# A change to a kernel

A Trainium2 kernel in raw Bass. Each change is traced through the code before it is run; then its result is given, and at the end why.

## The inputs

From the reference program:

~~~python
D_MODEL = 1024
BATCH = 1
SEQ = 1024
DEPTH = 1
DEC_BATCH = 8
DEC_SEQ = 4
PAST_LEN = 1024
PAGE_SIZE = 128
HEAD_DIM = 64
A_HEADS = 8
A_KV_HEADS = 2
A_GROUP = A_HEADS // A_KV_HEADS
IDX_HEADS = 8
IDX_DIM = 64
TOPK_MAX = 256
B_HEADS = 4
N_GROUPS = 3
DILATED_GROUPS = ((128, 1), (512, 4), (2048, 16))
MEM_TOKENS = 256
MEM_HEADS = 4
D_FF = ((8 * D_MODEL // 3 + 255) // 256) * 256
ROPE_THETA = 10000.0
RMS_EPS = 1e-6
BLOCK_Q = 128
A_Q = A_HEADS * HEAD_DIM
A_KV = A_KV_HEADS * HEAD_DIM
IDX_Q = IDX_HEADS * IDX_DIM
B_W = B_HEADS * HEAD_DIM
MEM_W = MEM_HEADS * HEAD_DIM
IN_SPLITS = (A_Q, A_KV, A_KV, IDX_Q, IDX_DIM, IDX_HEADS) + (B_W,) * (3 * N_GROUPS) + (D_MODEL, D_MODEL)
D_IN = sum(IN_SPLITS)
SPLIT_OFFSETS = tuple(int(c) for c in np.cumsum(IN_SPLITS)[:-1])
ATTN_SCALE = HEAD_DIM ** -0.5
IDX_SCALE = (IDX_HEADS * IDX_DIM) ** -0.5
kernel_name = "hybrid_dsa_dilated_gated_decoder_step"
~~~

The reference program's inputs, by name, type and shape:

~~~text
x_prompt: float32 [1, 1024, 1024]
x_sample: float32 [8, 4, 1024]
mem_prompt: float32 [1, 256, 1024]
cache_attn_kv: float32 [1, 80, 128, 2, 2, 64]
cache_idx_k: float32 [1, 80, 128, 64]
cache_win1_kv: float32 [1, 8, 128, 2, 4, 64]
cache_win2_kv: float32 [1, 8, 512, 2, 4, 64]
cache_win3_kv: float32 [1, 8, 1024, 2, 4, 64]
cache_mem_kv: float32 [1, 8, 256, 2, 4, 64]
page_table: int32 [8, 8]
g_mix: float32 [1, 1024]
w_in: float32 [1, 1024, 5704]
w_br_a: float32 [1, 512, 1024]
w_br_b: float32 [1, 256, 1024]
w_out: float32 [1, 1024, 1024]
g_mem: float32 [1, 1024]
w_mem_q: float32 [1, 1024, 256]
w_mem_kv: float32 [1, 1024, 512]
w_mem_o: float32 [1, 256, 1024]
g_ffn: float32 [1, 1024]
w_ffn_in: float32 [1, 1024, 5632]
w_ffn_out: float32 [1, 2816, 1024]
g_final: float32 [1024]
~~~

## The kernel

This version passes the check below. Parts that the changes do not touch are left out, as marked.

~~~python
import numpy as np
import concourse.bass as bass
from concourse import mybir
from contextlib import ExitStack
F32 = mybir.dt.float32
F32R = mybir.dt.float32r
I32 = mybir.dt.int32
ALU = mybir.AluOpType
ACT = mybir.ActivationFunctionType
AX = mybir.AxisListType.X
P = 128
D = 1024
KC = D // P
# ... lines 14 to 49 left out
COLS = PROJ + GATES
RAW = 2
# ... lines 52 to 83 left out
def constants():
    c = {}
    c["ident"] = np.eye(P, dtype=np.float32)
    half = HD // 2
# ... lines 88 to 117 left out
def alloc(nc, ctx):
    def sb(name, shape, dt=F32):
        return ctx.enter_context(nc.sbuf_tensor(name, shape, dt))
    def ps(name, shape, dt=F32):
        return ctx.enter_context(nc.psum_tensor(name, shape, dt))
    handles = []
    def sem(name):
        handles.append(nc.alloc_semaphore(name))
        return handles[-1]
    ctx.callback(lambda: (nc.clear_and_free_semaphores(handles), nc.all_engine_barrier()))
    return sb, ps, sem
def project_and_select(nc, d, sel, spare):
    ctx = ExitStack()
    with ctx:
        sb, ps, sem = alloc(nc, ctx)
        n_all = [sb(f"n_{x}", [P, KC * T + TP - T], F32R) for x in ("hi", "lo")]
        n_hi, n_lo = [x[:, 0:KC * T].rearrange("p (k t) -> p k t", t=T) for x in n_all]
        w_raw = sb("w_raw", [P, RAW, 4, 384])
        w_hi = sb("w_hi", [P, 2, KC, 384], F32R)
        w_lo = sb("w_lo", [P, 2, KC, 384], F32R)
# ... lines 138 to 140 left out
        ident = sb("ident1", [P, P])
# ... lines 142 to 179 left out
        s_const = sem("s_const")
        s_x = [sem(f"s_x{u}") for u in range(2)]
        s_raw = [sem(f"s_raw{u}") for u in range(RAW)]
        s_whi = sem("s_whi")
        s_wlo = sem("s_wlo")
# ... lines 185 to 193 left out
        s_z = sem("s_z")
# ... lines 195 to 222 left out
        s_new = sem("s_new")
# ... lines 224 to 263 left out
        def stores(s):
            n, i, third = STEPS[s]
            kind, c0, ncol, _ = COLS[n]
# ... lines 267 to 311 left out
        with nc.Block() as block:
# ... lines 313 to 593 left out
            def _(pool):
# ... lines 595 to 625 left out
                pool.wait_ge(s_const, 16 * 6)
# ... lines 627 to 666 left out
            def _(dve):
# ... lines 668 to 672 left out
                def mean(i):
                    r0, r = rows(i)
                    dve.wait_ge(s_ssq, i + 1)
                    dve.tensor_scalar(stat[0:r, i, 2:3], stat[0:r, i, 0:1], 1.0 / D, EPS, ALU.mult, ALU.add).then_inc(s_mean, 1)
# ... lines 677 to 690 left out
                dve.wait_ge(s_const, 16 * 6)
# ... lines 692 to 754 left out
                for u, (g, b) in enumerate(WIN_UNITS):
# ... lines 756 to 760 left out
                    if u == 6:
                        dve.wait_ge(s_new, 16 * 11)
# ... lines 763 to 777 left out
                dve.tensor_tensor(st[:, 5, :], st[:, 7, 0:1].broadcast_to([P, 3]), st[:, 2, :], ALU.subtract).then_inc(s_diff, 1)
# ... lines 779 to 792 left out
            def _(pe):
# ... lines 794 to 802 left out
                def project(s):
                    n, i, third = STEPS[s]
                    w = COLS[n][2]
                    if s == FIRST_STEP[n]:
                        pe.wait_ge(s_whi, 2 * n + 2)
                        pe.wait_ge(s_wlo, 2 * n + 2)
# ... lines 809 to 825 left out
                    m.then_inc(s_z, 1)
# ... lines 827 to 837 left out
                pe.wait_ge(s_const, 16 * 6)
# ... lines 839 to 943 left out
                for s in range(FIRST_STEP[NIDX], len(STEPS)):
# ... lines 945 to 966 left out
                        turn_logits()
                    if s == PROBS_AT:
                        turn_probs()
                    for u in READ_AT.get(s, []):
# ... lines 971 to 977 stand in the diff
    return (g == 0 and u > 0) or (g == 1 and u % 2 == 1)
def block_rows(ap, g, u):
    dil = GROUPS[g][1]
    v = ap[0:SEQ, :].rearrange("(j r) c -> r j c", r=dil)
    if dil == 1:
        return [(0, v[0, u * P:(u + 1) * P, :])]
# ... lines 984 to 990 stand in the diff
        ident = sb("ident2", [P, P])
        masks = sb("masks2", [P, 3 * P])
        b_row = sb("b_row", [P, BR, ZB])
        qk_t = sb("qk_t", [P, 3, 4, P])
        ob_row = sb("ob_row", [P, OR, OBW])
        probs = sb("probs", [P, 3, 1024])
        probs_t = sb("probs_t", [P, 2, 1024])
        p_s = ps("p_s", [P, 2, 1024])
# ... lines 999 to 1007 stand in the diff
        s_sm = sem("w_sm")
        s_exp = sem("w_exp")
        s_pt = sem("w_pt")
        s_ptA = sem("w_ptA")
        s_ptD = sem("w_ptD")
        s_pv = sem("w_pv")
        s_oev = sem("w_oev")
        s_ob = [sem(f"w_ob{u}") for u in range(OR)]
# ... lines 1016 to 1020 left out
            return BH * (2 * P if has_prev(*B_JOBS[j]) else P)
        second = [sum(width(k) > 512 for k in range(j + 1)) for j in range(NB_J)]
        pieces = [len(block_rows(d["z_b"][0], g, u)) for g, u in B_JOBS]
        loaded_b = [16 * sum(pieces[k] for k in range(j % BR, j + 1, BR)) for j in range(NB_J)]
        stored_b = [16 * sum(pieces[k] for k in range(j % OR, j + 1, OR)) for j in range(NB_J)]
# ... lines 1026 to 1044 stand in the diff
                    act.wait_ge(s_xt, j + 1)
                    if j >= 3:
                        act.wait_ge(s_qk, j - 1)
                    act.activation(qk_t[:, j % 3, :, :], p_x[:, :].rearrange("p (a c) -> p a c", c=P), ACT.Copy).then_inc(s_xev, 1)
                def exp(j):
                    act.wait_ge(s_sm, j + 1)
                    u, w = j % 3, width(j) // BH
                    for h in range(BH):
                        e = act.activation(probs[:, u, h * w:(h + 1) * w], probs[:, u, h * w:(h + 1) * w], ACT.Exp, scale=-1.0,
                                           bias=ob_row[:, j % OR, 256 + h:257 + h], accum_out=ob_row[:, j % OR, 260 + h:261 + h])
                    e.then_inc(s_exp, 1)
                def take_probs(j):
                    act.wait_ge(s_pt, j + 1)
                    if j >= 2:
                        act.wait_ge(s_pv, j - 1)
                    act.activation(probs_t[:, j % 2, 0:512], p_t[:, 0, 0:512], ACT.Copy).then_inc(s_ptA, 1)
                def take_block(j):
                    g, u = B_JOBS[j]
                    act.wait_ge(s_pv, j + 1)
                    act.activation(ob_row[:, j % OR, 0:256], p_o[:, 0:256], ACT.Copy).then_inc(s_oev, 1)
                    act.wait_ge(s_oev, j + 1)
                    act.wait_ge(s_exp, j + 1)
                    for p0, dst in block_rows(d["o_b"][g], g, u):
                        act.dma_start(dst, ob_row[p0:p0 + dst.shape[0], j % OR, :]).then_inc(s_ob[j % OR], 16)
# ... lines 1069 to 1078 left out
            def _(dve):
                def soft(j):
# ... lines 1081 to 1085 left out
                    if j >= OR:
                        dve.wait_ge(s_ob[j % OR], stored_b[j - OR])
                    w = width(j) // BH
                    m0 = 2 * P if a == 2 else (0 if has_prev(a, b) else P)
                    for h in range(BH):
                        c = h % 2 * 512 + h // 2 * w
                        t = dve.tensor_tensor_reduce(out=probs[:, u, h * w:(h + 1) * w], in0=p_s[:, j % 2, c:c + w],
                                                     in1=masks[:, m0:m0 + w], scale=-ATT_SCALE, scalar=3.0e38,
                                                     op0=ALU.add, op1=ALU.min, accum_out=ob_row[:, j % OR, 256 + h:257 + h])
                    t.then_inc(s_sm, 1)
                def take_probs(j):
                    w = width(j)
                    if w <= 512:
                        return
                    dve.wait_ge(s_pt, j + 1)
# ... lines 1101 to 1110 stand in the diff
            def _(pe):
                def turn(j):
                    if j:
                        pe.wait_ge(s_xev, j)
                    pe.wait_ge(s_brow[j % BR], loaded_b[j])
                    for c in range(4):
                        m = pe.transpose(p_x[:, c * P:(c + 1) * P], b_row[:, j % BR, c * P:(c + 1) * P], ident[:, :])
# ... lines 1118 to 1132 left out
                def turn_probs(j):
                    pe.wait_ge(s_exp, j + 1)
                    if j:
                        pe.wait_ge(s_ptA, j)
                        if second[j - 1]:
                            pe.wait_ge(s_ptD, second[j - 1])
# ... lines 1139 to 1151 stand in the diff
                        for n, v in enumerate(slots):
                            m = pe.matmul(p_o[:, h * HD:(h + 1) * HD], probs_t[:, j % 2, c * P:(c + 1) * P],
# ... lines 1154 to 1160 stand in the diff
                    if it < NB_J:
                        logits(it)
                    if 0 <= it - 2 < NB_J:
                        turn_probs(it - 2)
                    if 0 <= it - 3 < NB_J:
# ... lines 1166 to 1170 left out
MAX_AT = {m: x for x, m in enumerate(MAXES)}
AUX = [[] for _ in range(NU + 6)]
def fill_aux():
# ... lines 1174 to 1177 left out
    for i in range(NT):
# ... lines 1179 to 1187 left out
        for x, job in enumerate(jobs):
# ... lines 1189 to 1198 left out
TURN_AT = {t: n for n, t in enumerate(TURN_ORDER)}
TAKEN_A = [sum(t[0] in TURN_KINDS_A for t in TURN_ORDER[:n + 1]) for n in range(len(TURN_ORDER))]
TAKEN_D = [sum(t[0] in TURN_KINDS_D for t in TURN_ORDER[:n + 1]) for n in range(len(TURN_ORDER))]
def attend_sparse(nc, d, sel, oa, kv_pages):
    ctx = ExitStack()
    with ctx:
        sb, ps, sem = alloc(nc, ctx)
        ident = sb("ident_a", [P, P])
# ... lines 1207 to 1227 left out
        p_o = ps("pa_o", [P, 2, 512])
        p_m = ps("pa_m", [P, 2, 512])
        p_t = ps("pa_t", [P, 2, 512])
        s_const = sem("a_const")
# ... lines 1232 to 1248 left out
        s_pv = sem("a_pv")
# ... lines 1250 to 1259 left out
        with nc.Block() as block:
            @block.sync
            def _(sp):
                def load_tile(i):
                    if i >= 2:
                        sp.wait_ge(s_turn, TURN_AT[("k", i - 2, 0)] + 1)
                    rows = d["z_a"][i * P:(i + 1) * P, :]
                    queries = rows[:, 0:512].rearrange("p (h e) -> p h e", h=AH)
                    keys = rows[:, 512:640].rearrange("p (g e) -> p g e", g=AKV)
                    for c in range(2):
                        sp.dma_start(a_q[:, i % 2, :, c, :], queries).then_inc(s_row[i % 2], 16)
                        sp.dma_start(a_k[:, i % 2, :, c, :], keys).then_inc(s_row[i % 2], 16)
                    sp.dma_start(v_ext[:, i, :, 0:HD], rows[:, 640:768].rearrange("p (g e) -> p g e", g=AKV)).then_inc(s_v[i % 2], 16)
                def load_page(q):
                    pg = sp.value_load(pages[0:1, q:q + 1], min_val=0, max_val=d["n_phys"] - 1)
                    sp.dma_start(kv_pages[:, q // NPG, q % NPG, :], d["cache_attn_kv"][bass.ds(pg, 1), :, :].rearrange("a p c -> (a p) c")).then_inc(s_kv, 16)
                sp.dma_start(cur[:, :], d["att_mask"][:, P:2 * P]).then_inc(s_const, 16)
                sp.dma_start(ident[:, :], d["ident"]).then_inc(s_const, 16)
                load_tile(0)
                load_tile(1)
                sp.dma_start(pages[:, :], d["page_table"].rearrange("b j -> (b j)").unsqueeze(0)).then_inc(s_pages, 16)
                sp.wait_ge(s_pages, 16)
                for i in range(2, NT):
                    load_tile(i)
                    for q in range(PAGED * NPG * (i - 2) // (NT - 2), PAGED * NPG * (i - 1) // (NT - 2)):
                        load_page(q)
                sp.wait_ge(s_kv, 16 * PAGED * NPG)
            @block.scalar
            def _(act):
                def take(t):
                    kind, i, c = t
# ... lines 1291 to 1312 left out
                def exp(k):
                    act.wait_ge(s_sc, k + 1)
                    if k >= 4:
                        act.wait_ge(s_pv, k - 3)
                    act.activation(e_t[:, k % 4, :], p_s[:, k % 2, :], ACT.Exp, scale=ATT_SCALE).then_inc(s_exp, 1)
                def take_out(n):
                    act.wait_ge(s_pv, last_of(n) + 1)
                    if n >= 2:
                        act.wait_ge(s_turn, TURN_AT[("t", n // 2 - 1, n % 2)] + 1)
                    act.activation(o_t[0:HD + 1, n % 2, :], p_o[0:HD + 1, n % 2, :], ACT.Copy).then_inc(s_oT, 1)
                act.wait_ge(s_const, 32)
# ... lines 1324 to 1336 left out
            def _(pool):
                def copy_hi(i, g):
                    pool.wait_ge(s_tA, TAKEN_A[TURN_AT[("q", i, g)]])
                    if i >= 3:
                        pool.wait_ge(s_sc, UNITS_TO[i - 2])
                    pool.tensor_copy(q_m[0:HD, i % 3, 4 * g:4 * g + 4, :], q_st[0:HD, i % 3, 4 * g:4 * g + 4, :]).then_inc(s_qm, 1)
                def keep_window(g, b):
                    dst = d["new_win_sample"][g]
                    keep = dst.shape[1] - DS
                    have = d["cache_win"][g].shape[1]
                    pool.dma_start(dst[b, 0:keep, :], d["cache_win"][g][b, have - keep:have, :]).then_inc(s_win, 16)
                pool.memset(v_ext[:, :, :, HD:HD + 1], 1.0)
                pool.memset(nm_row[:, :, 0:HD], 0.0).then_inc(s_set, 1)
                pool.wait_ge(s_set, 1)
                for g in range(3):
                    keep = d["new_win_sample"][g].shape[1] - DS
                    new = d["z_b"][g][SEQ:T, :].rearrange("(b t) c -> b t c", t=DS)
                    pool.dma_start(d["new_win_sample"][g][:, keep:keep + DS, :], new[:, :, 256:768]).then_inc(s_win, 16)
                for i in range(NT):
                    copy_hi(i, 0)
                    copy_hi(i, 1)
                    for x in range(3 * i, 3 * i + 3):
                        keep_window(x // DB, x % DB)
                pool.wait_ge(s_win, 16 * 3 * (DB + 1))
            @block.vector
            def _(dve):
                done = [0]
                def take(t):
                    kind, i, c = t
# ... lines 1366 to 1385 left out
                    if kind == "q":
                        lo = q_st[HD:P, i % 3, 4 * c:4 * c + 4, :]
                        dve.tensor_tensor(lo, src[HD:P, :, :], lo.bitcast(F32), ALU.subtract).then_inc(s_tD, 1)
                    elif kind == "k":
                        x = slice(i * P, (i + 1) * P)
                        dve.tensor_tensor(k_lo[0:HD, :, x], src[0:HD, 0:2, :], k_hi[0:HD, :, x].bitcast(F32), ALU.subtract).then_inc(s_tD, 1)
                    else:
                        x = slice(i * P, (i + 1) * P)
                        dve.tensor_tensor(oa[1][:, 2 * c:2 * c + 2, x], src[:, 0:2, :], oa[0][:, 2 * c:2 * c + 2, x].bitcast(F32),
                                          ALU.subtract).then_inc(s_tD, 1)
# ... lines 1396 to 1409 left out
                dve.wait_ge(s_const, 32)
# ... lines 1411 to 1421 left out
            def _(pe):
                def turn(t):
                    kind, i, c = t
# ... lines 1425 to 1457 left out
                def maxes(i, h):
# ... lines 1459 to 1462 left out
                    for c in range((i + 4) // 4):
# ... lines 1464 to 1467 left out
                        pe.matmul(p_m[:, x % 2, 0:w], q_st[:, i % 3, h, :], k_hi[:, h // 4, 512 * c:512 * c + w], start=True, stop=True).then_inc(s_mx, 1)
# ... lines 1469 to 1484 left out
                def values(k):
# ... lines 1486 to 1494 left out
                    pe.matmul(p_o[0:HD + 1, n % 2, :], v_ext[:, c, g, :], e_t[:, k % 4, :], start=(c == 0), stop=(c == i)).then_inc(s_pv, 1)
                pe.wait_ge(s_const, 32)
# ... lines 1497 to 1514 left out
def attend_sample_a(nc, d, sel, oa, ob, kv_pages, spare):
    ctx = ExitStack()
    with ctx:
        sb, ps, sem = alloc(nc, ctx)
        ident = sb("ident3", [P, P])
# ... lines 1520 to 1544 left out
        p_o = ps("p_o3", [P, 512])
        p_t = ps("p_t3", [P, 2, 512])
        s_const = sem("b_const")
# ... lines 1548 to 1562 left out
        s_kt = sem("b_kt")
        s_ktev = sem("b_ktev")
# ... lines 1565 to 1569 left out
        s_pv = sem("b_pv")
# ... lines 1571 to 1577 left out
        with nc.Block() as block:
            @block.sync
            def _(sp):
                sp.dma_start(ident[:, :], d["ident"]).then_inc(s_const, 16)
                sp.dma_start(hmask[:, :], d["head_mask"]).then_inc(s_const, 16)
                sp.dma_start(row_exp[:, :, :], d["row_exp"].rearrange("r (u c) -> r u c", u=2)).then_inc(s_const, 16)
                sp.dma_start(pages[:, :], d["page_table"].rearrange("b j -> (b j)").unsqueeze(0)).then_inc(s_pages, 16)
                for g in range(3):
                    sp.dma_start(cb[:, g, :, :], d["o_b"][g].rearrange("(i p) c -> p i c", p=P)).then_inc(s_cb, 16)
                sp.dma_start(q_row[:, :, :], d["z_qa"].rearrange("r c -> (r c)").rearrange("(u p e) -> p u e", u=2, e=HD)).then_inc(s_q, 16)
                new = d["z_a"][SEQ:T, :]
                sp.dma_start(k_new[:, :], new[:, 512:640]).then_inc(s_q, 16)
                sp.wait_ge(s_pad, 1)
                sp.dma_start(v_new[0:NS, :], new[:, 640:768]).then_inc(s_q, 16)
                sp.wait_ge(s_pages, 16)
                for q in range(PAGED * NPG, DB * NPG):
                    pg = sp.value_load(pages[0:1, q:q + 1], min_val=0, max_val=d["n_phys"] - 1)
                    b = q // NPG - PAGED
                    sp.dma_start(kv_late[:, b, q % NPG, :], d["cache_attn_kv"][bass.ds(pg, 1), :, :].rearrange("a p c -> (a p) c")).then_inc(s_kv[b], 16)
                os_rows = d["o_s"].rearrange("r c -> (r c)").rearrange("(u p e) -> u p e", u=2, e=HD)
                for u in range(2):
                    sp.wait_ge(s_oh, u + 1)
                    sp.dma_start(os_rows[u], o_half[:, u, 1, :]).then_inc(s_ost, 16)
                sp.wait_ge(s_ost, 32)
                sp.dma_start(o_row[:, :], d["o_s"]).then_inc(s_orow, 16)
            @block.scalar
            def _(act):
                act.activation(ob[0][:, :, SEQ:T], spare[:, 0:2 * NS].rearrange("p (c r) -> p c r", c=2), ACT.Copy).then_inc(s_obs, 1)
                act.wait_ge(s_diff, 1)
                act.activation(ex[:, :, :, :], ex[:, :, :, :], ACT.Exp).then_inc(s_ex, 1)
                act.wait_ge(s_qt, 1)
                act.activation(q_t[:, :, :], p_x[:, 0, 0:2 * P].rearrange("p (u c) -> p u c", u=2), ACT.Copy)
                act.activation(k_newt[:, :], p_x[:, 1, 0:NS], ACT.Copy).then_inc(s_qtev, 1)
                for b in range(DB):
                    act.wait_ge(s_kt, b + 1)
                    if b >= 2:
                        act.wait_ge(s_qk, b - 1)
                    act.activation(k_t[:, b % 2, :].rearrange("p (a c) -> p a c", a=2), p_x[:, :, :], ACT.Copy).then_inc(s_ktev, 1)
                    if b % 4 == 3:
                        u = b // 4
                        act.wait_ge(s_sm, u + 1)
                        act.activation(probs[:, 0:NKS], probs[:, 0:NKS], ACT.Exp, scale=-1.0, bias=st[:, u, 0:1],
                                       accum_out=st[:, u, 1:2]).then_inc(s_exp, 1)
                        for c in range(3):
                            w = min(4, 9 - 4 * c)
                            act.wait_ge(s_pt, 3 * u + c + 1)
                            act.activation(probs_t[:, 4 * c:4 * c + w, :], p_t[:, c % 2, 0:w * P].rearrange("p (a c) -> p a c", c=P),
                                           ACT.Copy).then_inc(s_ptev, 1)
                for i in range(NT):
                    act.wait_ge(s_ct, i + 1)
                    act.activation(ob[0][:, :, i * P:(i + 1) * P], p_t[:, i % 2, 0:256].rearrange("p (a c) -> p a c", a=2), ACT.Copy).then_inc(s_chi, 1)
                act.wait_ge(s_ot, 1)
                act.activation(oa[0][:, :, SEQ:T], p_n[:, 0:4 * NS].rearrange("p (a c) -> p a c", a=4), ACT.Copy).then_inc(s_ohi, 1)
            @block.gpsimd
            def _(pool):
                pool.memset(v_new[:, :], 0.0).then_inc(s_pad, 1)
                pool.memset(probs[:, NKS:9 * P], 0.0).then_inc(s_pad, 1)
            @block.vector
            def _(dve):
# ... lines 1637 to 1641 left out
                dve.wait_ge(s_const, 48)
# ... lines 1643 to 1671 left out
                def out(u):
# ... lines 1673 to 1675 left out
                    dve.wait_ge(s_pv, 4 * u + 4)
# ... lines 1677 to 1692 left out
                for i in range(NT):
                    dve.wait_ge(s_chi, i + 1)
                    dve.tensor_tensor(ob[1][:, :, i * P:(i + 1) * P], p_t[:, i % 2, 0:256].rearrange("p (a c) -> p a c", a=2),
                                      ob[0][:, :, i * P:(i + 1) * P].bitcast(F32), ALU.subtract).then_inc(s_clo, 1)
# ... lines 1697 to 1702 left out
            def _(pe):
                pe.wait_ge(s_const, 48)
# ... lines 1705 to 1712 left out
                def turn_keys(b):
                    if b >= PAGED:
                        pe.wait_ge(s_kv[b - PAGED], 16 * NPG)
                    if b:
                        pe.wait_ge(s_ktev, b)
# ... lines 1718 to 1721 left out
                    t.then_inc(s_kt, 1)
                def values(u):
                    for c in range(3):
# ... lines 1725 to 1727 left out
                        elif u:
# ... lines 1729 to 1735 left out
                    for b in range(4):
                        r = 32 * b
                        for k in range(9):
                            v = kv_of(4 * u + b)[:, k, P:2 * P] if k < NPG else v_new[:, :]
                            m = pe.matmul(p_o[r:r + 32, 0:P], probs_t[:, k, r:r + 32], v, start=(k == 0), stop=(k == 8))
                        m.then_inc(s_pv, 1)
                turn_keys(0)
                for b in range(DB):
# ... lines 1744 to 1753 left out
                    pe.wait_ge(s_ktev, b + 1)
# ... lines 1755 to 1771 left out
                        t = pe.transpose(p_t[:, i % 2, c * P:(c + 1) * P], ob_row[:, i, c * P:(c + 1) * P], ident[:, :])
                    t.then_inc(s_ct, 1)
                pe.wait_ge(s_orow, 16)
                pe.wait_ge(s_sm, 2)
# ... lines 1776 to 1857 stand in the diff
        self.s_sum, self.s_mean, self.s_root, self.s_col, self.s_wide, self.s_inv = (sem(f"{name}_{x}") for x in ("sum", "mn", "root", "col", "wide", "inv"))
    def tensor_sum(self, pe):
        for i in range(TILES):
            r = NS if i == NT else P
# ... lines 1862 to 1872 left out
    def vector(self, dve):
        dve.wait_ge(self.s_sum, 1)
        sums = self.p_sum[:, 0:2 * TILES].rearrange("p (i c) -> p i c", c=2)
        dve.tensor_scalar(self.st[:, 0, 0:NT], sums[:, 0:NT, 0], 1.0 / D, EPS, ALU.mult, ALU.add)
        dve.tensor_scalar(self.st[0:NS, 0, NT:TILES], sums[0:NS, NT:TILES, 0], 1.0 / D, EPS, ALU.mult, ALU.add).then_inc(self.s_mean, 1)
# ... lines 1878 to 1889 left out
def merge(nc, d, oa, ob, h_t, n, inv, w_first, gains):
    ctx = ExitStack()
    with ctx:
        sb, ps, sem = alloc(nc, ctx)
        ident = sb("ident6", [P, P])
        w_raw = sb("w_raw6", [P, 2, KC, P])
        w_hi = sb("w_hi6", [P, 2, KC, P], F32R)
        w_lo = sb("w_lo6", [P, 2, KC, P], F32R)
        gate = sb("gate6", [P, 3, 2, THIRD])
        x_in = [w_first[:, D * u:D * u + D] for u in range(2)]
# ... lines 1900 to 1902 left out
        p_y = ps("p_y6", [P, 2, 2, 512])
        p_x = ps("p_x6", [P, 2, 512])
        s_const = sem("e_const")
# ... lines 1906 to 1910 left out
        s_whi = sem("e_whi")
        s_wlo = sem("e_wlo")
# ... lines 1913 to 1927 left out
        with nc.Block() as block:
            @block.sync
            def _(sp):
                sp.dma_start(ident[:, :], d["ident"]).then_inc(s_const, 16)
                def load_w(m):
                    if m >= 2:
                        sp.wait_ge(s_whi, m - 1)
                        sp.wait_ge(s_wlo, m - 1)
                    if m < KC:
                        cols = slice(m * P, (m + 1) * P)
                        sp.dma_start(w_raw[:, m % 2, 0:4, :], d["w_br_a"][0, :, cols].rearrange("(k p) c -> p k c", p=P)).then_inc(s_w[m % 2], 16)
                        sp.dma_start(w_raw[:, m % 2, 4:6, :], d["w_br_b"][0, :, cols].rearrange("(k p) c -> p k c", p=P)).then_inc(s_w[m % 2], 16)
                    else:
                        cols = slice((m - KC) * P, (m - KC + 1) * P)
                        sp.dma_start(w_raw[:, m % 2, :, :], d["w_out"][0, :, cols].rearrange("(k p) c -> p k c", p=P)).then_inc(s_w[m % 2], 32)
# ... lines 1943 to 1967 left out
                for u in range(2):
                    sp.dma_start(w_first[:, D * u:D * u + D].rearrange("p (k c) -> p k c", k=4), wq[:, 4 * u:4 * u + 4, :]).then_inc(s_next, 16)
# ... lines 1970 to 1973 left out
            def _(act):
                def split_hi(m):
# ... lines 1976 to 1979 left out
                    act.activation(w_hi[:, m % 2, 0:k, :], w_raw[:, m % 2, 0:k, :], ACT.Copy).then_inc(s_whi, 1)
# ... lines 1981 to 2005 left out
            def _(pool):
                for q in range(3, NBR):
                    t = q % 3
                    pool.wait_ge(s_sq, q + 1)
                    if q >= 6:
                        pool.wait_ge(s_acc, q - 5)
                    a = acc[:, t * THIRD:(t + 1) * THIRD]
                    pool.tensor_tensor(a, a, sq[:, t, :], ALU.add).then_inc(s_acc, 1)
            @block.vector
            def _(dve):
                def split_lo(m):
                    dve.wait_ge(s_whi, m + 1)
                    k = 6 if m < KC else KC
                    dve.tensor_tensor(w_lo[:, m % 2, 0:k, :], w_raw[:, m % 2, 0:k, :], w_hi[:, m % 2, 0:k, :].bitcast(F32), ALU.subtract).then_inc(s_wlo, 1)
                def y_low(s):
                    m, t = steps[s]
                    dve.wait_ge(s_yhi, s + 1)
                    dve.tensor_tensor(n[1][:, m, t * THIRD:(t + 1) * THIRD], prod[:, s % 2, 0, :],
                                      n[0][:, m, t * THIRD:(t + 1) * THIRD].bitcast(F32), ALU.subtract).then_inc(s_ylo, 1)
# ... lines 2025 to 2053 left out
            def _(pe):
                pe.wait_ge(s_const, 16)
# ... lines 2056 to 2064 left out
                for s, (m, t) in enumerate(steps):
                    u = m % 2
                    if t == 0:
                        pe.wait_ge(s_whi, m + 1)
                        pe.wait_ge(s_wlo, m + 1)
# ... lines 2070 to 2085 left out
def attend_mem(nc, d, km_t, vm, h_t, n, inv_in, inv_out, w_first, gains):
    ctx = ExitStack()
    with ctx:
        sb, ps, sem = alloc(nc, ctx)
        ident = sb("ident7", [P, P])
        ones = sb("ones7", [P, 2])
        w_raw = w_first
        w_hi = sb("w_hi7", [P, 2 * D], F32R)
        w_lo = sb("w_lo7", [P, 2 * D], F32R)
# ... lines 2095 to 2114 left out
        p_o = ps("p_o7", [P, 512])
        p_x = ps("p_x7", [P, 512])
        s_const = sem("f_const")
        s_w = [sem(f"f_w{u}") for u in range(2)]
        s_whi = sem("f_whi")
        s_wlo = sem("f_wlo")
# ... lines 2121 to 2126 left out
        s_kt = sem("f_kt")
        s_ktev = sem("f_ktev")
# ... lines 2129 to 2148 left out
        s_pv = sem("f_pv")
# ... lines 2150 to 2158 left out
        s_hi = sem("f_hi")
        s_lo = sem("f_lo")
# ... lines 2161 to 2170 left out
        with nc.Block() as block:
            @block.sync
            def _(sp):
                sp.dma_start(ident[:, :], d["ident"]).then_inc(s_const, 16)
                sp.dma_start(ones[:, :], d["ones"][:, 0:2]).then_inc(s_const, 16)
                for b in range(DB):
                    if b >= 2:
                        sp.wait_ge(s_kt, b - 1)
                    src = d["cache_mem_kv"][b].rearrange("(a p) c -> p a c", p=P)
                    sp.dma_start(k_in[:, b % 2, :, :], src[:, :, 0:256]).then_inc(s_k[b % 2], 16)
                    sp.dma_start(v_s[:, b, :, :], src[:, :, 256:512]).then_inc(s_v, 16)
                sp.wait_ge(s_wlo, 2)
                for u in range(2):
                    sp.dma_start(w_raw[:, D * u:D * u + D], d["w_mem_o"][0, u * P:(u + 1) * P, :]).then_inc(s_w[u], 16)
                sp.wait_ge(s_wlo, 4)
                win = d["w_ffn_in"][0].rearrange("(k p) c -> p k c", p=P)
                for e in range(2):
                    sp.dma_start(w_first[:, D * e:D * e + D].rearrange("p (k c) -> p k c", k=KC), win[:, :, DFF * e:DFF * e + P]).then_inc(s_first, 16)
                sp.wait_ge(s_first, 32)
            @block.scalar
            def _(act):
                def split_hi(f):
# ... lines 2193 to 2196 left out
                    act.activation(w_hi[:, D * u:D * u + D], w_raw[:, D * u:D * u + D], ACT.Copy).then_inc(s_whi, 1)
# ... lines 2198 to 2267 left out
            def _(pool):
                pool.memset(q_bd[:, :, :], 0.0).then_inc(s_pad, 1)
                done = 0
                for s, (m, t) in enumerate(outs):
                    if m == 0:
                        continue
                    pool.wait_ge(s_sq, s + 1)
                    if done:
                        pool.wait_ge(s_acc, done)
                    a = acc[:, t * THIRD:(t + 1) * THIRD]
                    pool.tensor_tensor(a, a, sq[:, done % 3, :], ALU.add).then_inc(s_acc, 1)
                    done += 1
# ... lines 2280 to 2379 left out
            def _(pe):
# ... lines 2381 to 2418 left out
                for s in range(NQ):
# ... lines 2420 to 2443 left out
                    if s == 0:
                        pe.wait_ge(s_const, 32)
# ... lines 2446 to 2448 left out
                for it in range(LAST):
# ... lines 2450 to 2479 left out
                    if 0 <= i < NT:
# ... lines 2481 to 2490 left out
                        m.then_inc(s_pv, 1)
# ... lines 2492 to 2495 left out
                pe.wait_ge(s_whi, 4)
                pe.wait_ge(s_wlo, 4)
# ... lines 2498 to 2509 left out
def feed_forward(nc, d, h_t, n, inv, w_first, gains):
    ctx = ExitStack()
    with ctx:
        sb, ps, sem = alloc(nc, ctx)
        ident = sb("ident8", [P, P])
# ... lines 2515 to 2535 left out
        s_const = sem("g_const")
# ... lines 2537 to 2547 left out
        s_t, s_sq, s_mean, s_root, s_inv, s_n = sem("g_t"), sem("g_sq"), sem("g_mean"), sem("g_root"), sem("g_inv"), sem("g_n")
        s_out = [sem(f"g_out{u}") for u in range(3)]
# ... lines 2550 to 2571 left out
        with nc.Block() as block:
            @block.sync
            def _(sp):
                win = d["w_ffn_in"][0].rearrange("(k p) c -> p k c", p=P)
                def load(j, u, slot):
                    f = 2 * j + u
                    if not pair_is(j, 0):
                        sp.wait_ge(s_ghi, f - 1)
                        sp.wait_ge(s_glo, f - 1)
                    for e in range(0 if first(j, u) else 2):
                        sp.dma_start(g_raw[u][:, e, :].rearrange("p (k c) -> p k c", k=KC), win[:, :, bass.ds(f * P + DFF * e, P)]).then_inc(s_rg[u], 16)
                    if u:
                        for v in range(2):
                            if not pair_is(j, 0):
                                sp.wait_ge(s_ohi, 2 * j - 1 + v)
                                sp.wait_ge(s_olo, 2 * j - 1 + v)
                            sp.dma_start(o_raw[:, v, :], d["w_ffn_out"][0, bass.ds((2 * j + v) * P, P), :]).then_inc(s_ro[v], 16)
                sp.dma_start(ident[:, :], d["ident"]).then_inc(s_id, 16)
                sp.dma_start(ones[:, :], d["ones"][:, 0:2]).then_inc(s_id, 16)
                steps(sp, load)
                sp.wait_ge(s_olo, 2 * PAIRS)
                sp.dma_start(gain_row, d["g_final"].partition_broadcast(P)).then_inc(s_const, 16)
                for i in range(TILES):
                    r0, r = i * P, (NS if i == NT else P)
                    sp.wait_ge(s_n, i + 1)
                    sp.dma_start(d["y_sample"] if i == NT else d["y_prompt"][r0:r0 + r, :], rows[i % 3][0:r, :]).then_inc(s_out[i % 3], 16)
                for u in range(3):
                    sp.wait_ge(s_out[u], 16 * ((TILES + 2 - u) // 3))
            @block.scalar
            def _(act):
# ... lines 2602 to 2634 left out
                for q in range(OUTS):
                    for i in turn_at.get(q, []):
                        r = NS if i == NT else P
                        act.wait_ge(s_t, i + 1)
# ... lines 2639 to 2642 left out
            def _(dve):
                def split_first():
                    dve.wait_ge(s_half[0], 1)
                    dve.tensor_tensor(g_lo[:, 0, 0, :], g_raw[0][:, 0, :], g_hi[:, 0, 0, :].bitcast(F32), ALU.subtract).then_inc(s_half[1], 1)
                    dve.wait_ge(s_ghi, 1)
                    dve.tensor_tensor(g_lo[:, 0, 1, :], g_raw[0][:, 1, :], g_hi[:, 0, 1, :].bitcast(F32), ALU.subtract).then_inc(s_glo, 1)
                def late_low(m, t):
                    x = slice(t * THIRD, (t + 1) * THIRD)
                    dve.scalar_tensor_tensor(out=n[1][:, m, x], in0=h_t[:, m, x], scalar=gains[:, 1, m:m + 1], in1=n[0][:, m, x].bitcast(F32),
                                             op0=ALU.mult, op1=ALU.subtract).then_inc(s_low, 1)
                def split_gate(f, u):
                    dve.wait_ge(s_ghi, f + 1)
                    dve.tensor_tensor(g_lo[:, u, :, :], g_raw[u][:, :, :], g_hi[:, u, :, :].bitcast(F32), ALU.subtract).then_inc(s_glo, 1)
                def split_out(j):
                    for u in range(2):
                        dve.wait_ge(s_ohi, 2 * j + u + 1)
                        dve.tensor_tensor(o_lo[:, u, :], o_raw[:, u, :], o_hi[:, u, :].bitcast(F32), ALU.subtract).then_inc(s_olo, 1)
# ... lines 2660 to 2666 left out
                def step(j, u, slot):
# ... lines 2668 to 2672 left out
                    for t in range(3):
# ... lines 2674 to 2688 left out
                        dve.tensor_tensor(a_lo[:, slot, t, :], prod[:, (u + t) % 2, :], a_hi[:, slot, t, :].bitcast(F32), ALU.subtract).then_inc(s_alo, 1)
# ... lines 2690 to 2698 left out
                def mean(i):
                    r = NS if i == NT else P
                    dve.wait_ge(s_sq, i + 1)
                    dve.tensor_scalar(stat[0:r, i, 1:2], stat[0:r, i, 0:1], 1.0 / D, EPS, ALU.mult, ALU.add).then_inc(s_mean, 1)
                def out_row(i):
# ... lines 2704 to 2707 left out
                    if i >= 3:
                        dve.wait_ge(s_out[i % 3], 16 * (i // 3))
# ... lines 2710 to 2712 left out
                dve.wait_ge(s_const, 16)
# ... lines 2714 to 2721 left out
            def _(pe):
                def gate_up(j, u):
                    f = 2 * j + u
                    if first(j, u):
                        for half in s_half:
                            pe.wait_ge(half, 1)
# ... lines 2728 to 2730 left out
                    for t in range(3):
# ... lines 2732 to 2735 left out
                        for e in range(2):
# ... lines 2737 to 2739 left out
                            for k in range(KC):
                                w = slice(k * P, (k + 1) * P)
                                for p, (a, b) in enumerate(((g_hi, n[0]), (g_hi, n[1]), (g_lo, n[0]))):
# ... lines 2743 to 2750 left out
                def out(j, parity, order):
# ... lines 2752 to 2754 left out
                    for q, (m, t) in enumerate(order):
# ... lines 2756 to 2758 left out
                        for u in range(2):
                            for p, (a, b) in enumerate(((o_hi, a_hi), (o_hi, a_lo), (o_lo, a_hi))):
# ... lines 2761 to 2765 left out
                def turn(i):
# ... lines 2767 to 2772 left out
                    m.then_inc(s_t, 1)
# ... lines 2774 to 2780 left out
def run_phases(nc, d):
    with ExitStack() as outer:
        def on(stack, name, shape, dt=F32, side="left"):
            return stack.enter_context(nc.sbuf_tensor(name, shape, dt, side=side))
        with ExitStack() as mixers:
            with ExitStack() as choice:
                sel = on(choice, "sel", [P, SEL_COLS], side="right")
                spare = on(choice, "spare", [P, P], side="right")
                project_and_select(nc, d, sel, spare)
# ... lines 2790 to 2800 stand in the diff
                ob = [on(mixers, f"ob_{x}", [P, 2, T], F32R) for x in ("hi", "lo")]
                attend_sample_a(nc, d, sel, oa, ob, kv_pages, spare)
            h_t = on(outer, "h_t", [P, KC, T], side="right")
            n = [on(outer, f"n_t_{x}", [P, KC, T], F32R, side="right") for x in ("hi", "lo")]
            w_first = on(outer, "w_first", [P, 2 * D], side="right")
            gains = on(outer, "gains", [P, 2, KC], side="right")
            before = outer.enter_context(ExitStack())
            inv_mem = on(before, "inv_mem", [P, T], side="right")
            merge(nc, d, oa, ob, h_t, n, inv_mem, w_first, gains)
        attend_mem(nc, d, km_t, vm, h_t, n, inv_mem, inv_ffn, w_first, gains)
        before.close()
        feed_forward(nc, d, h_t, n, inv_ffn, w_first, gains)
_INS = ["x_prompt", "x_sample", "mem_prompt", "cache_attn_kv", "cache_idx_k", "cache_win1_kv", "cache_win2_kv",
        "cache_win3_kv", "cache_mem_kv", "page_table", "g_mix", "w_in", "w_br_a", "w_br_b", "w_out", "g_mem",
        "w_mem_q", "w_mem_kv", "w_mem_o", "g_ffn", "w_ffn_in", "w_ffn_out", "g_final"]
_OUTS = [("y_prompt", (1, SEQ, D)), ("y_sample", (DB, DS, D)), ("new_kv_prompt", (1, 1, SEQ, 2, AKV, HD)),
# ... lines 2817 to 2821 left out
def build(nc, a, o):
    d = {k: a[k] for k in ("w_in", "g_mix", "g_mem", "g_ffn", "w_br_a", "w_br_b", "w_out", "w_mem_q", "w_mem_kv",
# ... lines 2824 to 2827 left out
    d["mem_prompt"] = a["mem_prompt"].rearrange("a t c -> (a t) c")
# ... lines 2829 to 2840 left out
    d["new_mem_kv"] = o["new_mem_kv_prompt"].rearrange("l b t s h e -> (l b t) (s h e)")
# ... lines 2842 to 2869 left out
~~~

## The check

Each version is built for the chip and then run in the instruction-level simulator with its race detector on. The run must end, and the outputs must be finite and agree with the reference within bounds. A version can fail by a data race, a semaphore race, a deadlock, NaN or inf, wrong values, a read of memory that it has not written, or a refusal by the build. The simulator fills memory that was never written with NaN and refuses most reads of bytes that still belong to an earlier tile.

## Change 1, to the kernel above

~~~diff
--- before.py
+++ after.py
@@ -971,7 +971,7 @@
                         read_values(u)
 B_JOBS = [(g, u) for g in range(3) for u in range(NT)]
 NB_J = len(B_JOBS)
-BR, OR = 7, 5
+BR, OR = 16, 5
 PAGED = 6
 OBW = 264
 def has_prev(g, u):
@@ -984,7 +984,12 @@
     if dil == 4:
         return [(0, v[u // 2, (u % 2) * P:(u % 2 + 1) * P, :])]
     return [(0, v[2 * u, :, :]), (64, v[2 * u + 1, :, :])]
-def attend_window(nc, d, m_in, w_raw):
+SIDE = {3 + k: ("m", k, 0) for k in range(KC)}
+SIDE.update({13: ("z", 0, 0), 14: ("z", 1, 0), 16: ("t", 0, 0), 17: ("t", 1, 0), 18: ("z", 0, 1), 20: ("z", 1, 1)})
+SIDE_NO = {j: n + 1 for n, j in enumerate(sorted(SIDE))}
+SIDE_OF = {SIDE[j]: SIDE_NO[j] for j in SIDE}
+SPLIT_FROM = 8
+def attend_window(nc, d, km_t, vm):
     ctx = ExitStack()
     with ctx:
         sb, ps, sem = alloc(nc, ctx)
@@ -999,9 +1004,24 @@
         p_t = ps("p_t", [P, 2, 512])
         p_o = ps("p_o", [P, 512])
         p_x = ps("p_x", [P, 512])
-        s_const = sem("w_const")
+        p_side = p_o[:, 256:512]
+        m_in = sb("m_in", [P, 2, D])
+        m_hi = sb("m_hi", [P, KC, 2 * P], F32R)
+        m_lo = sb("m_lo", [P, KC, 2 * P], F32R)
+        w_raw = sb("w_mem_raw", [P, KC, 512])
+        w_hi = sb("w_hi5", [P, KC, 512], F32R)
+        w_lo = sb("w_lo5", [P, KC, 512], F32R)
+        k_row = sb("k_row5", [P, 2, 256])
+        s_ident = sem("w_ident")
+        s_mask = sem("w_mask")
+        s_min = sem("w_min")
+        s_wraw = sem("w_wraw")
+        s_whi = sem("w_whi")
+        s_wlo = sem("w_wlo")
+        s_mhi = sem("w_mhi")
+        s_side = sem("w_side")
+        s_new = sem("w_new")
         s_brow = [sem(f"w_brow{u}") for u in range(BR)]
-        s_mem = sem("w_mem")
         s_xt = sem("w_xt")
         s_xev = sem("w_xev")
         s_qk = sem("w_qk")
@@ -1026,19 +1046,26 @@
         with nc.Block() as block:
             @block.sync
             def _(sp):
-                sp.dma_start(ident[:, :], d["ident"]).then_inc(s_const, 16)
-                sp.dma_start(masks[:, :], d["att_mask"]).then_inc(s_const, 16)
+                sp.dma_start(ident[:, :], d["ident"]).then_inc(s_ident, 16)
                 for j in range(NB_J):
                     g, u = B_JOBS[j]
+                    if j == 1:
+                        sp.dma_start(masks[:, :], d["att_mask"]).then_inc(s_mask, 16)
+                    if j == 6:
+                        sp.dma_start(m_in[:, :, :], d["mem_prompt"].rearrange("(i p) c -> p i c", p=P)).then_inc(s_min, 16)
+                    if j == 9:
+                        sp.dma_start(w_raw[:, :, :], d["w_mem_kv"][0].rearrange("(k p) c -> p k c", p=P)).then_inc(s_wraw, 16)
                     if j >= BR:
                         sp.wait_ge(s_pv, j - BR + 2)
                     for p0, src in block_rows(d["z_b"][g], g, u):
                         sp.dma_start(b_row[p0:p0 + src.shape[0], j % BR, :], src).then_inc(s_brow[j % BR], 16)
-                sp.dma_start(m_in[:, :, :], d["mem_prompt"].rearrange("(i p) c -> p i c", p=P)).then_inc(s_mem, 16)
-                sp.dma_start(w_raw[:, :, :], d["w_mem_kv"][0].rearrange("(k p) c -> p k c", p=P)).then_inc(s_mem, 16)
+                for half, kept in enumerate((k_row, vm)):
+                    for i in range(2):
+                        sp.wait_ge(s_side, SIDE_OF[("z", i, half)])
+                        sp.dma_start(d["new_mem_kv"][i * P:(i + 1) * P, 256 * half:256 * half + 256], kept[:, i, :]).then_inc(s_new, 16)
                 for j in range(NB_J - OR, NB_J):
                     sp.wait_ge(s_ob[j % OR], stored_b[j])
-                sp.wait_ge(s_mem, 32)
+                sp.wait_ge(s_new, 64)
             @block.scalar
             def _(act):
                 def take_turned(j):
@@ -1101,10 +1128,30 @@
                     if j >= 2:
                         dve.wait_ge(s_pv, j - 1)
                     dve.tensor_copy(probs_t[:, j % 2, 512:w], p_t[:, 1, 0:w - 512]).then_inc(s_ptD, 1)
-                dve.wait_ge(s_const, 32)
+                def split_weight(k):
+                    dve.wait_ge(s_wraw, 16)
+                    dve.tensor_copy(w_hi[:, k, :], w_raw[:, k, :]).then_inc(s_whi, 1)
+                    dve.wait_ge(s_whi, k + 1)
+                    dve.tensor_tensor(w_lo[:, k, :], w_raw[:, k, :], w_hi[:, k, :].bitcast(F32), ALU.subtract).then_inc(s_wlo, 1)
+                def take_side(j):
+                    kind, a, b = SIDE[j]
+                    dve.wait_ge(s_pv, j + 1)
+                    if kind == "m":
+                        dve.tensor_copy(m_hi[:, a, :], p_side).then_inc(s_mhi, 1)
+                        dve.wait_ge(s_mhi, a + 1)
+                        dve.tensor_tensor(m_lo[:, a, :], p_side, m_hi[:, a, :].bitcast(F32), ALU.subtract).then_inc(s_side, 1)
+                    elif kind == "z":
+                        dve.tensor_copy((vm if b else k_row)[:, a, :], p_side).then_inc(s_side, 1)
+                    else:
+                        dve.tensor_copy(km_t[:, a, :], p_side).then_inc(s_side, 1)
+                dve.wait_ge(s_mask, 16)
                 for it in range(NB_J + 2):
                     if it < NB_J:
                         soft(it)
+                    if it - 4 in SIDE:
+                        take_side(it - 4)
+                    if 0 <= it - SPLIT_FROM < KC:
+                        split_weight(it - SPLIT_FROM)
                     if 0 <= it - 2 < NB_J:
                         take_probs(it - 2)
             @block.tensor
@@ -1139,13 +1186,33 @@
                     for c in range(width(j) // P):
                         m = pe.transpose(p_t[:, c // 4, c % 4 * P:(c % 4 + 1) * P], probs[:, j % 3, c * P:(c + 1) * P], ident[:, :])
                     m.then_inc(s_pt, 1)
+                def side(j):
+                    kind, a, b = SIDE[j]
+                    if SIDE_NO[j] > 1:
+                        pe.wait_ge(s_side, SIDE_NO[j] - 1)
+                    if kind == "m":
+                        pe.wait_ge(s_min, 16)
+                        for i in range(2):
+                            pe.transpose(p_o[:, 256 + i * P:256 + (i + 1) * P], m_in[:, i, a * P:(a + 1) * P], ident[:, :])
+                    elif kind == "z":
+                        pe.wait_ge(s_wlo, KC)
+                        for k in range(KC):
+                            for p, (x, y) in enumerate(((m_hi, w_hi), (m_lo, w_hi), (m_hi, w_lo))):
+                                pe.matmul(p_side, x[:, k, a * P:(a + 1) * P], y[:, k, 256 * b:256 * b + 256], start=(k == 0 and p == 0), stop=(k == KC - 1 and p == 2))
+                    else:
+                        for i in range(2):
+                            pe.transpose(p_o[:, 256 + i * P:256 + (i + 1) * P], k_row[:, i, a * P:(a + 1) * P], ident[:, :])
                 def values(j):
                     a, b = B_JOBS[j]
+                    if j:
+                        pe.wait_ge(s_oev, j)
+                    if j in SIDE:
+                        side(j)
+                    elif j - 1 in SIDE:
+                        pe.wait_ge(s_side, SIDE_NO[j - 1])
                     pe.wait_ge(s_ptA, j + 1)
                     if second[j]:
                         pe.wait_ge(s_ptD, second[j])
-                    if j:
-                        pe.wait_ge(s_oev, j)
                     slots = ([(j - 1) % BR] if has_prev(a, b) else []) + [j % BR]
                     c = 0
                     for h in range(BH):
@@ -1154,7 +1221,7 @@
                                           b_row[:, v, 512 + h * HD:512 + (h + 1) * HD], start=(n == 0), stop=(n == len(slots) - 1))
                             c += 1
                     m.then_inc(s_pv, 1)
-                pe.wait_ge(s_const, 32)
+                pe.wait_ge(s_ident, 16)
                 for it in range(LAST):
                     for j in turns[it]:
                         turn(j)
@@ -1776,82 +1843,6 @@
                 for c in range(4):
                     t = pe.transpose(p_n[:, c * NS:(c + 1) * NS], o_row[:, c * P:(c + 1) * P], ident[0:NS, 0:NS])
                 t.then_inc(s_ot, 1)
-def mem_project(nc, d, km_t, vm, m_in, w_raw):
-    ctx = ExitStack()
-    with ctx:
-        sb, ps, sem = alloc(nc, ctx)
-        ident = sb("ident5", [P, P])
-        m_hi = sb("m_hi", [P, KC, 2 * P], F32R)
-        m_lo = sb("m_lo", [P, KC, 2 * P], F32R)
-        w_hi = sb("w_hi5", [P, KC, 512], F32R)
-        w_lo = sb("w_lo5", [P, KC, 512], F32R)
-        k_row = sb("k_row5", [P, 2, 256])
-        p_m = ps("p_m", [P, 4, 512])
-        p_z = ps("p_z5", [P, 2, 512])
-        p_k = ps("p_k5", [P, 512])
-        s_in = sem("m_in_s")
-        s_t = sem("m_t")
-        s_hi = sem("m_hi_s")
-        s_lo = sem("m_lo_s")
-        s_whi = sem("m_whi")
-        s_wlo = sem("m_wlo")
-        s_z = sem("m_z")
-        s_ev = sem("m_ev")
-        s_kt = sem("m_kt")
-        s_ktev = sem("m_ktev")
-        s_out = sem("m_out")
-        with nc.Block() as block:
-            @block.sync
-            def _(sp):
-                sp.dma_start(ident[:, :], d["ident"]).then_inc(s_in, 16)
-                for i in range(2):
-                    sp.wait_ge(s_ev, 2 * i + 2)
-                    sp.dma_start(d["new_mem_kv"][i * P:(i + 1) * P, 0:256], k_row[:, i, :]).then_inc(s_out, 16)
-                    sp.dma_start(d["new_mem_kv"][i * P:(i + 1) * P, 256:512], vm[:, i, :]).then_inc(s_out, 16)
-                sp.wait_ge(s_out, 64)
-            @block.scalar
-            def _(act):
-                for u in range(2):
-                    act.activation(w_hi[:, 4 * u:4 * u + 4, :], w_raw[:, 4 * u:4 * u + 4, :], ACT.Copy).then_inc(s_whi, 1)
-                act.wait_ge(s_t, 1)
-                for q in range(4):
-                    a = act.activation(m_hi[:, 2 * q:2 * q + 2, :].rearrange("p k c -> p (k c)"), p_m[:, q, :], ACT.Copy)
-                a.then_inc(s_hi, 1)
-                for i in range(2):
-                    act.wait_ge(s_z, i + 1)
-                    act.activation(k_row[:, i, :], p_z[:, i, 0:256], ACT.Copy).then_inc(s_ev, 1)
-                    act.activation(vm[:, i, :], p_z[:, i, 256:512], ACT.Copy).then_inc(s_ev, 1)
-                act.wait_ge(s_kt, 1)
-                act.activation(km_t[:, :, :].rearrange("p c k -> p (c k)"), p_k[:, :], ACT.Copy).then_inc(s_ktev, 1)
-            @block.vector
-            def _(dve):
-                for u in range(2):
-                    dve.wait_ge(s_whi, u + 1)
-                    dve.tensor_tensor(w_lo[:, 4 * u:4 * u + 4, :], w_raw[:, 4 * u:4 * u + 4, :], w_hi[:, 4 * u:4 * u + 4, :].bitcast(F32), ALU.subtract).then_inc(s_wlo, 1)
-                dve.wait_ge(s_hi, 1)
-                for q in range(4):
-                    a = dve.tensor_tensor(m_lo[:, 2 * q:2 * q + 2, :].rearrange("p k c -> p (k c)"), p_m[:, q, :],
-                                          m_hi[:, 2 * q:2 * q + 2, :].rearrange("p k c -> p (k c)").bitcast(F32), ALU.subtract)
-                a.then_inc(s_lo, 1)
-            @block.tensor
-            def _(pe):
-                pe.wait_ge(s_in, 16)
-                for k in range(KC):
-                    for i in range(2):
-                        t = pe.transpose(p_m[:, k // 2, (k % 2 * 2 + i) * P:(k % 2 * 2 + i + 1) * P], m_in[:, i, k * P:(k + 1) * P], ident[:, :])
-                t.then_inc(s_t, 1)
-                pe.wait_ge(s_lo, 1)
-                pe.wait_ge(s_wlo, 2)
-                for i in range(2):
-                    for k in range(KC):
-                        for p, (a, b) in enumerate(((m_hi, w_hi), (m_lo, w_hi), (m_hi, w_lo))):
-                            m = pe.matmul(p_z[:, i, :], a[:, k, i * P:(i + 1) * P], b[:, k, :], start=(k == 0 and p == 0), stop=(k == KC - 1 and p == 2))
-                    m.then_inc(s_z, 1)
-                pe.wait_ge(s_ev, 4)
-                for c in range(2):
-                    for i in range(2):
-                        t = pe.transpose(p_k[:, (2 * c + i) * P:(2 * c + i + 1) * P], k_row[:, i, c * P:(c + 1) * P], ident[:, :])
-                t.then_inc(s_kt, 1)
 class InverseRoot:
     def __init__(self, name, sem, inv, p_sum, p_inv, ones, ident, st):
         self.inv, self.p_sum, self.p_inv, self.ones, self.ident, self.st = inv, p_sum, p_inv, ones, ident, st
@@ -2790,11 +2781,7 @@
                 inv_ffn = on(outer, "inv_ffn", [P, T])
                 km_t = inv_ffn[:, 0:4 * P].rearrange("p (c k) -> p c k", c=2)
                 vm = inv_ffn[:, 4 * P:8 * P].rearrange("p (c k) -> p c k", c=2)
-                with ExitStack() as loaded:
-                    m_in = on(loaded, "m_in", [P, 2, D])
-                    w_raw = on(loaded, "w_mem_raw", [P, KC, 512])
-                    attend_window(nc, d, m_in, w_raw)
-                    mem_project(nc, d, km_t, vm, m_in, w_raw)
+                attend_window(nc, d, km_t, vm)
                 oa = [on(mixers, f"oa_{x}", [P, 4, T], F32R) for x in ("hi", "lo")]
                 kv_pages = on(choice, "kv_pages", [P, PAGED, NPG, 2 * P], side="right")
                 attend_sparse(nc, d, sel, oa, kv_pages)
~~~

### Trace

1. Hunks in order.
 - `BR` goes from 7 to 16, so `b_row` and `s_brow` grow.
 - A `SIDE` table is added: jobs 3..10 are "m", 13, 14, 18 and 20 are "z", 16 and 17 are "t". `attend_window` now takes `km_t, vm`.
 - Buffers `m_in`, `m_hi`, `m_lo`, `w_raw`, `w_hi`, `w_lo` and `k_row` move in. `p_side = p_o[:, 256:512]`. New semaphores replace `s_const` and `s_mem`.
 - The sync queue spreads out the loads and stores `new_mem_kv`.
 - Vector gains `split_weight` and `take_side`.
 - Tensor gains `side`, and `values` moves its `s_oev` wait forward.
 - `mem_project` goes, and its caller changes.

2. Ring of 16. The sync queue for j>=16 does `sp.wait_ge(s_pv, j - BR + 2)`. At j=16 the value is 2, so values(0) and values(1) are done. Slot 0 held job 0, whose V is read by jobs 0 and 1. At j=23 the value is 9, so jobs 0..8 are done and slot 7 (job 7) is free. The turn of the old row came before its values on the same engine, and matmuls complete in order. `loaded_b` and `(j - 1) % BR` follow `BR`. The slot rule closes.

3. Space. In KiB: ident and masks 2, `b_row` 16*768*4 = 48 (ZB is 768 from q, k and v of 256 each), `qk_t` 6, `ob_row` 5.2, probs 12, `probs_t` 8, `m_in` 8, `m_hi` and `m_lo` 16, `w_raw` 16, `w_hi` and `w_lo` 32, `k_row` 2. That is about 155. `inv_ffn` adds about 4 and `spare` 0.5. The usable limit is about 208, leaving near 48 for `sel`, whose `SEL_COLS` is left out. The same `sel` later stands beside `oa` (33), `kv_pages` (48) and the sparse buffers, which bounds it loosely. No overflow is shown. PSUM is 4+2+1+1 = 8 banks, and `p_side` adds none.

4. Loads. Masks are loaded into `s_mask`, and only `soft` uses them, after `dve.wait_ge(s_mask, 16)`. The identity is used on tensor after `s_ident` 16. `m_in` is issued at j=6 with no earlier wait, and `side` waits `s_min` 16. `w_raw` is issued at j=9, and `split_weight` waits `s_wraw` 16. Each semaphore carries one DMA, so 16 means that it has landed.

5. Can one side result overwrite another before it is read? `SIDE_NO` is 1..8 for jobs 3..10, then 13:9, 14:10, 16:11, 17:12, 18:13, 20:14. side(4) waits `s_side` 1, and side(13) waits 8. Jobs 11, 15, 19 and 21 take the `elif` and wait 8, 10, 13 and 14. Every job that follows a side job therefore waits for Vector's last read before tensor writes the bank.

6. Tensor against ACT's read of columns 0:256: `pe.wait_ge(s_oev, j)` now precedes side(j). Block j-1 has thus been read before side(j) touches the bank. That is the reason for the move, and it holds.

7. Does a start flag in `values` damage the side data? A start clears written-bits over the bank, not data. The side group is complete before values(j) starts, and its 24 matmuls have one start and one stop with nothing in between. The four head groups already share the bank this way. `take_side(j)` waits `s_pv` j+1, which follows the side instructions in order. Data survives.

8. Deadlock. Vector at it=j+4 runs soft(j+4), then take_side(j). soft(j+4) needs logits(j+4), issued by tensor at its own it=j+4 before values(j+1), the first instruction to wait for side j. turn_probs(j+2), between them, needs exp(j+2) and take_probs(j+1), which Vector did at it=j+3. take_side(j) needs values(j) at tensor it=j+3, whose `s_ptD` came from Vector it=j+2. First trip j=3: Vector it=7, tensor it=6. Middle: side(13) at tensor it=16 needs `s_wlo` 8, given by split_weight(7) at Vector it=15, which needs nothing of tensor past logits(15). Last: take_side(20) at it=24, inside range(26), needs values(20), whose inputs are complete; values(21) then passes at 14. Scalar's order is left out, but it needs nothing from Vector beyond soft and take_probs, of which enough came earlier. No cycle appears.

9. Vector's reads after its own writes. `w_hi` is followed by `dve.wait_ge(s_whi, k + 1)`. `m_hi` is followed by `s_mhi` a+1, with a running 0..7 in job order. Both waits stand before the subtraction. Tensor reads the pairs after `s_wlo` 8 and `s_side` 8, which imply the high parts too. `k_row` has both tiles at `s_side` 10, and side(16) waits 10.

10. Values. "m" puts tokens of tile i at columns i*128 of chunk a, as before. "z" uses token tile a and weight half b: b=0 gives K rows, b=1 gives `vm`. "t" puts k_row[:, i, a*P..] at i*128 of `km_t[:, a, :]`, equal to the old (2c+i) layout. Weight and memory high parts now come from Vector's `tensor_copy` into F32R rather than Scalar's Copy. The low part is taken from the stored high part, so the sum stays consistent if the cast rounds. The Trainium skill does not say how either engine rounds to F32R. Low parts were already written to F32R by Vector.

11. Stores. The sync queue waits 9, 10, 13 and 14 for its four stores, then `s_new` 64. None of these sources is rewritten in this phase, and all increments are waited for before the clear.

12. Does anything order Scalar's `take_block(j)` with Vector's `take_side(j)`? Both wait only for `s_pv` j+1 and then read one bank, columns 0:256 and 256:512. Nothing printed orders them. The Trainium skill's PSUM page says that two engines reading one bank and quadrant together collide on the chip, reads against reads included. The check, however, is the simulator with its race detector. These are two reads of disjoint bytes with no write among them, which is not a memory race in the usual sense; whether a bank check there counts reads is not shown. This stays open as the main risk.

13. Weighing. Slot reuse, order of tensor writes, layouts, semaphore totals and progress all close. The riskiest new access is Vector's read of `p_side`; tensor's next write is closed by `pe.wait_ge(s_side, SIDE_NO[j] - 1)` and its `elif`. What remains is the read-read overlap with Scalar in bank `p_o`, plus unseen `sel` size. The forecast is a pass, with a bank conflict as the main alternative.

Verdict before the run: it passes the check (chance of passing: 69 in 100).

### Result

The version failed with a data race.

~~~text
PsumBankConflict: PSUM bank conflict (core 0): DVE READ(p_o) and the earlier Activation READ(p_o) both use PSUM bank 6, partitions 0-31, and nothing orders them: the earlier instruction is Activation instruction #532 and engine DVE is only synchronized with Activation instructions through #526.
Prior Instruction I-8784 : ACT Activation wait:S[w_pv]>=4 out=[dt.float32@ob_row_set+792:[[1320, 128], [1, 256]]] in=[dt.float32@p_o_set:[[512, 128], [1, 256]], 0, 1, 0] func=ActivationFunctionType.Copy  update:S[w_oev]++1
[cut]
~~~

## Trying a fix

Step 12 found this fault. Activation instruction #532, waiting `w_pv` >= 4, is `take_block(3)`; DVE, synchronized only through #526, reads bank 6 in `take_side(3)`. The check counts reads. Vector must wait for `s_oev` at `j + 1`; existing `s_side` waits already hold back the next block.

~~~diff
--- before.py
+++ after.py
@@ -1137,4 +1137,5 @@
                     kind, a, b = SIDE[j]
                     dve.wait_ge(s_pv, j + 1)
+                    dve.wait_ge(s_oev, j + 1)
                     if kind == "m":
                         dve.tensor_copy(m_hi[:, a, :], p_side).then_inc(s_mhi, 1)
~~~

The wait puts every read of `p_side` after `take_block(j)`. The next `take_block` follows `values(j + 1)`, which waits for Vector's `s_side`, so the opposite order is closed too, and no increment of `s_oev` races the wait. Tensor already needs `s_oev` at `j + 1` before that block, so a cycle is unlikely, though Scalar's loop is left out. Vector's rounding to F32R is a smaller risk that the first fault may hide. Chance of passing: 88 in 100.

The patched version passed the check.

The run confirms that ordering Vector's reads after Scalar's copy satisfies the check and that the left-out Scalar loop forms no cycle with the new wait; the patched version was not run on a chip. The patch cures the fault. It gives up the overlap of the two reads; the missing order between them was the fault itself. The kept `dve.wait_ge(s_pv, j + 1)` is now redundant, because `take_block(j)` waits for the same count before it raises `s_oev`.

## Why change 1 failed

The deciding rule is in the Trainium skill's PSUM page: two engines on one bank and quadrant collide, reads against reads and disjoint columns included. Before the change Scalar alone read `p_o` in this phase, and `mem_project` used tensors of its own. On a chip, overlapping reads could raise error 1004 and return mostly wrong data, as that page measured; this kernel on a chip is not run.

The trace in hindsight. Step 12 found the exact pair and rightly said that nothing printed orders them. It went wrong in leaving the finding open: it called two reads of disjoint bytes no race in the usual sense and left it unsettled whether the check counts them. The message shows that the check counts them, as the PSUM page that the step cited does for the chip. Step 13 then ranked a fault present at every side job below a pass.

Step 6 ordered tensor's writes after Scalar's read, and step 5 ordered them after Vector's read. Neither covers the two readers against each other.

Step 8 said that Scalar "needs nothing from Vector beyond soft and take_probs". Of direct waits in the printed Scalar code this holds. It leaves out the path through tensor: Scalar's `take_probs` and `take_block` wait for `s_pv`, and `values` waits for `s_side`, so Scalar also depends on Vector's `take_side`. The patched version adds a wait of Vector on Scalar and still passed, so no cycle results.

To carry over. No two engines may access one PSUM bank in the same 32-partition quadrant at once, whether they read or write. So when a change puts a second result in unused columns of a bank, on partitions of the same quadrant, and a different engine evacuates it, check that the two evacuating reads are ordered with each other. Waiting on the same producer semaphore does not order them, and disjoint columns do not help.
